# A change to a kernel

A Trainium2 kernel in raw Bass. Each change is traced through the code before it is run; then its result is given, and at the end why.

## The inputs

From the reference program:

~~~python
D_MODEL = 1024
BATCH = 1
SEQ = 256
DEPTH = 2
DEC_BATCH = 8
DEC_SEQ = 4
PAST_LEN = 2048
PAGE_SIZE = 128
N_A_LAYERS = DEPTH // 2
N_B_LAYERS = DEPTH - N_A_LAYERS
N_DENSE = (DEPTH + 1) // 2
N_MOE = DEPTH // 2
CONV_CH = D_MODEL
CONV_W = 31
HEAD_DIM = 64
N_HEADS = D_MODEL // HEAD_DIM
N_KV_HEADS = 4
GROUP = N_HEADS // N_KV_HEADS
WINDOW = 128
BLOCK = WINDOW
NUM_BUCKETS = 32
MAX_DISTANCE = 128
D_FF = 2816
N_EXPERTS = 8
TOP_K = 2
D_FF_EXPERT = 3584
EPS = 1e-6
kernel_name = 'yoco_conformer_swa_sink_moe_step'
_drawn_inputs = setup_inputs
def setup_inputs(seed: int = 0) -> dict:
    key = jax.random.key(seed)
    ks = iter(jax.random.split(key, 40))
    def nrm(shape, scale):
        return jax.random.normal(next(ks), shape, jnp.float32) * scale
    def gain(shape):
        return 1.0 + nrm(shape, 0.02)
    HD = N_HEADS * HEAD_DIM
    return {
        'x_prompt': nrm((BATCH, SEQ, D_MODEL), 1.0),
        'x_sample': nrm((DEC_BATCH, DEC_SEQ, D_MODEL), 1.0),
        'state_conv': nrm((N_A_LAYERS, DEC_BATCH, CONV_W - 1, CONV_CH), 0.5),
        'cache_k_win': nrm((DEC_BATCH, WINDOW, N_KV_HEADS, HEAD_DIM), 1.0),
        'cache_v_win': nrm((DEC_BATCH, WINDOW, N_KV_HEADS, HEAD_DIM), 1.0),
        'g_conv_norm': gain((N_A_LAYERS, D_MODEL)),
        'w_pw1': nrm((N_A_LAYERS, D_MODEL, 2 * CONV_CH), D_MODEL ** -0.5),
        'b_pw1': nrm((N_A_LAYERS, 2 * CONV_CH), 0.02),
        'w_dw': nrm((N_A_LAYERS, CONV_W, CONV_CH), CONV_W ** -0.5),
        'b_dw': nrm((N_A_LAYERS, CONV_CH), 0.02),
        'g_ln': gain((N_A_LAYERS, CONV_CH)),
        'b_ln': nrm((N_A_LAYERS, CONV_CH), 0.02),
        'w_pw2': nrm((N_A_LAYERS, CONV_CH, D_MODEL), CONV_CH ** -0.5),
        'b_pw2': nrm((N_A_LAYERS, D_MODEL), 0.02),
        'g_kv_norm': gain((D_MODEL,)),
        'w_kv': nrm((D_MODEL, 2 * N_KV_HEADS * HEAD_DIM), D_MODEL ** -0.5),
        'g_k_norm': gain((HEAD_DIM,)),
        'g_attn_norm': gain((N_B_LAYERS, D_MODEL)),
        'w_q': nrm((N_B_LAYERS, D_MODEL, HD), D_MODEL ** -0.5),
        'g_q_norm': gain((N_B_LAYERS, HEAD_DIM)),
        'sinks': nrm((N_B_LAYERS, N_HEADS), 1.0),
        'w_o': nrm((N_B_LAYERS, HD, D_MODEL), HD ** -0.5),
        'rel_bias': nrm((NUM_BUCKETS, N_HEADS), 0.5),
        'g_ffn_norm': gain((N_DENSE, D_MODEL)),
        'w_gate': nrm((N_DENSE, D_MODEL, D_FF), D_MODEL ** -0.5),
        'w_up': nrm((N_DENSE, D_MODEL, D_FF), D_MODEL ** -0.5),
        'w_down': nrm((N_DENSE, D_FF, D_MODEL), D_FF ** -0.5),
        'g_moe_norm': gain((N_MOE, D_MODEL)),
        'w_router': nrm((N_MOE, D_MODEL, N_EXPERTS), D_MODEL ** -0.5),
        'w_e_gate': nrm((N_MOE, N_EXPERTS, D_MODEL, D_FF_EXPERT), D_MODEL ** -0.5),
        'w_e_up': nrm((N_MOE, N_EXPERTS, D_MODEL, D_FF_EXPERT), D_MODEL ** -0.5),
        'w_e_down': nrm((N_MOE, N_EXPERTS, D_FF_EXPERT, D_MODEL), D_FF_EXPERT ** -0.5),
    }
def setup_inputs(seed=0):
    import zlib
    import numpy as np
    out = dict(_drawn_inputs(seed))
    spreads = {}
    factors = {'g_kv_norm': 8.09,
     'g_attn_norm': 27.073,
     'g_q_norm': 35.761,
     'sinks': 18.446,
     'g_ffn_norm': 3.633,
     'b_ln': 2.754,
     'g_moe_norm': 8.0}
    for name, (base, spread) in spreads.items():
        noise = np.random.default_rng([zlib.crc32(name.encode()), seed]).standard_normal(out[name].shape)
        drawn = base * np.exp(spread * noise) if base else spread * noise
        out[name] = __import__('jax').numpy.asarray(drawn.astype(out[name].dtype))
    for name, factor in factors.items():
        out[name] = (out[name] * factor).astype(out[name].dtype)
    return out
~~~

## The kernel

This version passes the check below. Parts that the changes do not touch are left out, as marked.

~~~python
from contextlib import ExitStack
import numpy as np
import concourse.bass as bass
from concourse import mybir
F32 = mybir.dt.float32
F32R = mybir.dt.float32r
I32 = mybir.dt.int32
ALU = mybir.AluOpType
ACT = mybir.ActivationFunctionType
AX = mybir.AxisListType
P = 128
D = 1024
KT_D = D // P
SEQ, NB, DS = 256, 8, 4
NS = NB * DS
T = SEQ + NS
TT = [(0, 128), (128, 128), (256, NS)]
CW = 31
HD, NH, NKV, GR = 64, 16, 4, 4
WIN = 128
# ... lines 21 to 23 left out
EPS = 1e-6
# ... lines 25 to 30 left out
LAND, RING = 6, 4
# ... lines 32 to 38 left out
PE_CHANNELS = [1, 3, 5, 7]
# ... lines 40 to 52 left out
U_V = U_K + 1
U_Q = U_V + 1
# ... lines 55 to 74 left out
def build(nc, io):
    with ExitStack() as ctx:
        def sb(name, shape, dt=F32, stack=ctx):
            return stack.enter_context(nc.sbuf_tensor(name, shape, dt))
        def sem(name):
            return ctx.enter_context(nc.semaphore(name))
        bank = [ctx.enter_context(nc.psum_tensor(f"bank{i}", [P, 512], F32)) for i in range(8)]
        STAT, MEAN = bank[7], bank[6]
        land = [sb(f"land{i}", [P, UNIT]) for i in range(LAND)]
        w_hi = [sb(f"w_hi{i}", [P, UNIT], F32R) for i in range(RING)]
        w_lo = [sb(f"w_lo{i}", [P, UNIT], F32R) for i in range(RING)]
# ... lines 86 to 88 left out
        sq = sb("sq", [P, 2, T])
        stats = sb("stats", [P, 2, T])
        sd, rr = stats[:, 0, :], stats[:, 1, :]
        raw = sb("raw", [P, RAW, T])
        g_q8 = sb("g_q8", [P, 1])
        phases = [0]
        def phase(*tensors):
            phases[0] += 1
            with ExitStack() as stack:
                return [sb(f"{n}_{phases[0]}", s, dt, stack) for n, s, dt in tensors]
        conv_mem = phase(("H_hi", [P, KT_D, T], F32R), ("H_lo", [P, KT_D, T], F32R),
                         ("gate_s", [P, 2, T], F32), ("Up", [P, KT_D, SEQ + CW - 1], F32),
                         ("Us", [P, KT_D, NB, DS + CW - 1], F32), ("C", [P, KT_D, T], F32),
                         ("win", [P, NB, DS, CW], F32), ("odd", [P, SEQ], F32), ("w_dw", [P, KT_D, CW], F32),
                         ("diag", [P, len(GROUPS), TAPS, P], F32), ("relb", [NREL, NH], F32),
                         ("buckets", [NREL, RLEN], F32), ("rb", [NH, RLEN], F32))
        H_hi, H_lo, gate_s, Up, Us, C, win, odd, w_dw, diag, relb, buckets, rb = conv_mem
        _, _, gate_f, A_hi, A_lo = phase(
            ("H_hi", [P, KT_D, T], F32R), ("H_lo", [P, KT_D, T], F32R), ("gate_f", [P, 2, T], F32),
            ("A_hi", [P, FH + 1, T], F32R), ("A_lo", [P, FH + 1, T], F32R))
# ... lines 109 to 120 stand in the diff
        bias_c = raw_flat[:, 1024:1024 + WIN]
        bias_n = small[:, 0, 28:28 + DS]
        r_tok = small[:, 1, 28:31]
        pTc = sq[:].rearrange("p a t -> p (a t)")[:, 0:512]
        pTn = stats[:].rearrange("p a t -> p (a t)")[0:NS, 0:512]
        moe = [("d_hi0", [P, UNIT], F32R), ("d_hi1", [P, UNIT], F32R),
# ... lines 127 to 132 left out
        (d_hi0, d_hi1, d_lo0, d_lo1, oe_hi, oe_lo, pick, PT, tok, slot_row, slot_gate, next_gate, slot_of, gate_of, lg, rt,
         cmp_, top, trips, xe_hi, xe_lo, xt, silu_g, he, heT_hi, heT_lo) = phase(
            *moe, ("xe_hi", [P, D], F32R), ("xe_lo", [P, D], F32R), ("xt", [SLOTS, D], F32),
            ("silu_g", [P, CH], F32), ("he", [SLOTS, CH], F32), ("heT_hi", [P, CH], F32R), ("heT_lo", [P, CH], F32R))
        Hm, H_tok, zero_row = phase(*moe, ("Hm", [P, KT_D, T], F32), ("H_tok", [P, 3, D], F32),
# ... lines 138 to 142 left out
        def c(name):
            return con[:, CON[name][0]:CON[name][1]]
        ident = c("ident")
        router = vec[:, VEC["router"][0]:VEC["router"][1]].rearrange("p (k e) -> p k e", k=KT_D)
        landed = [sem(f"landed{i}") for i in range(LAND)]
        hi_done = sem("hi_done")
        split = sem("split")
        used = sem("used")
        d_hi_done = sem("d_hi_done")
        d_split = sem("d_split")
        d_used = sem("d_used")
        in_vec, in_con, in_rel, in_state = (sem(n) for n in ("in_vec", "in_con", "in_rel", "in_state"))
        in_x = [sem(f"in_x{i}") for i in range(4)]
        sq_ready, sq_summed, sd_ready, rr_ready = (sem(n) for n in
                                                   ("sq_ready", "sq_summed", "sd_ready", "rr_ready"))
        raw_ready, h_hi_ready = sem("raw_ready"), sem("h_hi_ready")
        h_ready = [sem("h_ready_even"), sem("h_ready_odd")]
        dve_seq = sem("dve_seq")
        rel_sum, rb_ready, rb_stored = sem("rel_sum"), sem("rb_ready"), sem("rb_stored")
        sig_ready, u_ready, up_zero = sem("sig_ready"), sem("u_ready"), sem("up_zero")
        diag_ready, diag_used, cv_done, cp_ready = (sem(n) for n in ("diag_ready", "diag_used", "cv_done", "cp_ready"))
        in_dw, cs_ready = (sem(n) for n in ("in_dw", "cs_ready"))
        c_ready, mean_ready, xc_ready, ln_ready = (
            sem(n) for n in ("c_ready", "mean_ready", "xc_ready", "ln_ready"))
        pw2_done, x_conv = sem("pw2_done"), sem("x_conv")
        g_scaled, silu_ready, a_raw, a_hi_ready, a_ready = (
            sem(n) for n in ("g_scaled", "silu_ready", "a_raw", "a_hi_ready", "a_ready"))
        down_done, x_ffn = sem("down_done"), sem("x_ffn")
        kq_done, kq_sq, kq_ms, kq_sd, kq_ready = (
            sem(n) for n in ("kq_done", "kq_sq", "kq_ms", "kq_sd", "kq_ready"))
        v_done, v_ready, in_kc, in_vc = sem("v_done"), sem("v_ready"), sem("in_kc"), sem("in_vc")
        in_bias = [sem("in_bias0"), sem("in_bias1")]
        sc_done, s_ready, nm_ready, es_arg, p_ready, pn_ready = (
            sem(n) for n in ("sc_done", "s_ready", "nm_ready", "es_arg", "p_ready", "pn_ready"))
# ... lines 177 to 182 stand in the diff
        hm_ready, lg_done, lg_ready, htok_done, htok_ready, ex_ready, sel_ready, pos_done, route_ready = (
            sem(n) for n in ("hm_ready", "lg_done", "lg_ready", "htok_done", "htok_ready", "ex_ready",
                             "sel_ready", "pos_done", "route_ready"))
        h_stored, rt_inverse, htok_scaled, rows_placed, rows_ready, gates_ready, xt_ready, oe_hi_ready, zero_made, pick_zero, zero_stored, rows_seen, gate_kept = (
            sem(n) for n in ("h_stored", "rt_inverse", "htok_scaled", "rows_placed", "rows_ready", "gates_ready",
                             "xt_ready", "oe_hi_ready", "zero_made", "pick_zero",
                             "zero_stored", "rows_seen", "gate_kept"))
        P_ready, gathered, xe_hi_ready, xe_ready, PT_done, PT_ready = (
            sem(n) for n in ("P_ready", "gathered", "xe_hi_ready", "xe_ready", "PT_done", "PT_ready"))
        esilu_ready, he_ready, heT_done, heT_hi_ready, heT_ready = (
            sem(n) for n in ("esilu_ready", "he_ready", "heT_done", "heT_hi_ready", "heT_ready"))
        oe_ready, y_done, y_added = (
            sem(n) for n in ("oe_ready", "y_done", "y_added"))
        stored, conv_stored, kv_stored = sem("stored"), sem("conv_stored"), sem("kv_stored")
# ... lines 197 to 200 left out
        owner = [i for i in range(len(STEPS)) for _ in range(TURNS[i + 1] - TURNS[i])]
        OUT_STEPS = [i for i, _step in enumerate(STEPS) if _step is None or _step[0] % 2 == 1]
        FIRST_UNITS = [(0, 0), (0, 1), (1, 0), (1, 1)]
        def sample_out(rows, ng, i):
            return bank[6][rows, 256 * ng:256 * ng + 256].rearrange("p (b i g t) -> p i g b t", b=NB, i=2, g=GR)[:, i]
        def sample_rows(dst, rows, ng):
            return dst[rows, GR * ng:GR * ng + GR, SEQ:T].rearrange("p g (b t) -> p g b t", b=NB)
# ... lines 208 to 210 left out
        def probs(s):
            w = (STEPS[s][1] + 1) * P
            if P_HOME[s] == 2:
                return P3[:, :, 0:w]
            return S[:, P_HOME[s], 0:GR * w].rearrange("p (g s) -> p g s", g=GR)
# ... lines 216 to 222 left out
        def _(sp):
# ... lines 224 to 260 left out
        def _(pe):
# ... lines 262 to 387 left out
            for t in range(2):
# ... lines 389 to 392 left out
                last.then_inc(kq_done, 1)
            pe.wait_ge(kq_done, 2)
            pe.sem_inc(used, 1)
            def head_mean(i):
                pe.wait_ge(kq_sq, i + 1)
                if i >= 2:
                    pe.wait_ge(kq_sd, i - 1)
                pe.matmul(bank[4 + i % 2][:, 0:T], c("mean_head"), sq[:, i % 2, :], start=True,
                          stop=True).then_inc(kq_ms, 1)
            pe.wait_ge(split, U_V + 1)
            for i, (t0, nt) in enumerate(TT):
                for k in range(KT_D):
                    a = k * 256
                    last = mm3(bank[2 + i // 2][0:nt, 256 * (i % 2):256 * (i % 2) + 256],
                               H(k, t0, t0 + nt), (w_hi[U_V % RING][:, a:a + 256], w_lo[U_V % RING][:, a:a + 256]),
                               k == 0, k == KT_D - 1)
                if i < 2:
                    head_mean(i)
            last.then_inc(v_done, 1)
            pe.wait_ge(v_done, 1)
            pe.sem_inc(used, 1)
            pe.wait_ge(rr_ready, 4)
# ... lines 415 to 420 stand in the diff
                pe.wait_ge(kq_copied, t + 1 if t < 2 else max(2, t - 1))
                if t == 2:
                    pe.wait_ge(v_ready, 1)
                for k in range(KT_D):
                    if t == 0:
                        wait_h(4, k)
                    last = mm3(bank[t % 4][:, 0:T], wblock(n, KT_D * (t % 2) + k), G(k),
                               k == 0, k == KT_D - 1)
                last.then_inc(kq_done, 1)
                if t % 2:
# ... lines 431 to 443 stand in the diff
                        pair, half = divmod(b, 2)
                        at = (WIN + NS) * (pair % 2)
                        out = bank[2 * (s % 2) + pair // 2][64 * half:64 * half + 64, :]
                        for ng in range(2):
                            pe.matmul(out[:, at:at + WIN], QZ[:, ng, b, :], KC[:, ng, b, 0:WIN],
                                      start=(ng == 0), stop=(ng == 1))
                        for ng in range(2):
                            last = pe.matmul(out[:, at + WIN:at + WIN + NS], QZ[:, ng, b, :], K[:, ng, SEQ:T],
                                             start=(ng == 0), stop=(ng == 1))
# ... lines 453 to 455 left out
                ng, i = divmod(n, 2)
                rows = slice(HD * i, HD * i + HD)
                for g in range(GR):
                    q = Q[rows, GR * ng + g, P * b:P * b + P]
                    if b == 0:
                        last = pe.matmul(bank[2 * (s % 2)][:, P * g:P * g + P], q, K[rows, ng, 0:P],
                                         start=True, stop=True)
                    else:
                        last = pe.matmul(bank[2 * (s % 2) + g // 2][:, 2 * P * (g % 2):2 * P * (g % 2) + 2 * P],
                                         q, K[rows, ng, 0:2 * P], start=True, stop=True)
# ... lines 466 to 472 stand in the diff
                for m in range(TURNS[s], TURNS[s + 1]):
                    kb = m - TURNS[s]
                    if m >= 2:
                        pe.wait_ge(pT_ready, m - 1)
                    for g in range(GR):
                        out = bank[4 + m % 2][:, P * g:P * g + P]
                        if STEPS[s] is None:
                            src = SS[:, g, 0:WIN] if kb == 0 else SS[:, g, WIN:WIN + NS]
                            last = pe.transpose(out if kb == 0 else out[0:NS, :], src, ident)
                        else:
                            last = pe.transpose(out, probs(s)[:, g, P * kb:P * kb + P], ident)
                    last.then_inc(pT_done, 1)
            def attend(s):
                if STEPS[s] is None:
# ... lines 487 to 489 left out
                    for ng in range(2):
                        out = bank[6][:, 256 * ng:256 * ng + 256]
                        pe.matmul(out, V[0:NS, 2, P * ng:P * ng + P],
                                  pTn.rearrange("p (b n r) -> p b n r", b=NB, n=2)[:, :, ng, :], start=True, stop=False)
                        for b in range(NB):
                            a = 64 * b + 32 * ng
                            last = pe.matmul(out[:, 32 * b:32 * b + 32], VC[:, b, P * ng:P * ng + P],
                                             pTc[:, a:a + 32], start=False, stop=(b == NB - 1))
                    last.then_inc(pv_done, 1)
# ... lines 499 to 504 stand in the diff
                    m = TURNS[s] + kb
                    pe.wait_ge(pT_ready, m + 1)
                    last = pe.matmul(bank[6 + b][HD * i:HD * i + HD, :], V[:, kb, HD * n:HD * n + HD],
# ... lines 508 to 514 stand in the diff
                if s + 2 < len(STEPS):
                    scores(s + 2)
                if s >= 1:
                    attend(s - 1)
                turn_probs(s)
            attend(len(STEPS) - 1)
            def route_sums(k):
# ... lines 522 to 526 left out
                for i, (t0, nt) in enumerate(TT):
                    last = pe.matmul(STAT[0:nt, i:i + 1], sq[:, k % 2, t0:t0 + nt], c("mean_d")[:, 0:1],
# ... lines 529 to 666 left out
        def _(act):
# ... lines 668 to 670 left out
            def hi_to(m):
                nonlocal n_hi
                while n_hi < min(m, DENSE):
                    n = n_hi
                    act.wait_ge(landed[n % LAND], 16 * (n // LAND + 1))
                    if n >= RING:
                        act.wait_ge(used, n - RING + 1)
                    cols = DOWN_LAST * P if n in (U_DOWN[0] + DOWN_UNITS - 1, U_DOWN[1] + DOWN_UNITS - 1) else UNIT
                    act.copy(w_hi[n % RING][:, 0:cols], land[n % LAND][:, 0:cols]).then_inc(hi_done, 1)
                    n_hi += 1
            def square(q, src, k):
                if KT_D * q + k >= 2:
                    act.wait_ge(sq_summed, KT_D * q + k - 1)
                act.activation(sq[:, k % 2, :], src[:, k, :], ACT.Square).then_inc(sq_ready, 1)
            def root(q):
                act.wait_ge(sq_summed, KT_D * (q + 1))
                act.activation(sd[:], STAT[:, 0:T], ACT.Sqrt, bias=c("eps")).then_inc(sd_ready, 1)
            def h_hi(a, k, dst):
                m = h_number(a, k)
                act.wait_ge(raw_ready, m + 1)
                act.copy(dst[:, k, :], raw[:, m % RAW, :]).then_inc(h_hi_ready, 1)
# ... lines 692 to 700 left out
            def diagonals(m, g):
                if m >= 1:
                    act.wait_ge(diag_used, len(GROUPS) * (m - 1) + g + 1)
                for w in GROUPS[g]:
                    act.activation(diag[:, g, w - GROUPS[g][0], :], ident, ACT.Identity,
                                   scale=w_dw[:, PE_CHANNELS[m], w:w + 1]).then_inc(diag_ready, 1)
            def conv_out(m):
                act.wait_ge(cv_done, m + 1)
                act.activation(C[:, PE_CHANNELS[m], 0:SEQ], bank[4 + m % 2][:, 0:SEQ], ACT.Identity,
                               bias=v("b_dw", PE_CHANNELS[m])).then_inc(cp_ready, 1)
# ... lines 711 to 714 left out
            for j in range(KT_D):
# ... lines 716 to 719 left out
                act.activation(gate_s[:, j % 2, :], bank[2 * (j % 2) + 1][:, 0:T], ACT.Sigmoid,
                               bias=v("b_g", j)).then_inc(sig_ready, 1)
# ... lines 722 to 734 left out
            for k in range(KT_D):
# ... lines 736 to 738 left out
                act.activation(raw[:, m % RAW, :], C[:, k, :], ACT.Silu, bias=v("b_ln", k)).then_inc(raw_ready, 1)
# ... lines 740 to 771 left out
            act.dma_start(KC[:], io["kc"]).then_inc(in_kc, 16)
            act.dma_start(VC[:], io["vc"]).then_inc(in_vc, 16)
            hi_to(U_K + RING)
            def head_copy(i):
                act.wait_ge(kq_done, i + 1)
                act.copy(K[:, i, :] if i < 2 else Q[:, i - 2, :], bank[i if i < 2 else (i - 2) % 4][:, 0:T]).then_inc(kq_copied, 1)
            def head_square(i):
                src = K[:, i, :] if i < 2 else Q[:, i - 2, :]
                act.wait_ge(kq_scaled, i + 1)
                if i >= 2:
                    act.wait_ge(kq_ms, i - 1)
                act.activation(sq[:, i % 2, :], src, ACT.Square).then_inc(kq_sq, 1)
            def head_root(i):
                act.wait_ge(kq_ms, i + 1)
                if i >= 2:
                    act.wait_ge(kq_ready, i - 1)
                act.activation(raw[:, 2 + i % 2, :], bank[4 + i % 2][:, 0:T], ACT.Sqrt, bias=c("eps")).then_inc(kq_sd, 1)
            head_copy(0)
            head_copy(1)
            head_square(0)
            head_square(1)
            act.wait_ge(h_ready[0], 5 * KT_D // 2)
            act.wait_ge(h_ready[1], 5 * KT_D // 2)
            head_root(0)
            head_root(1)
            act.wait_ge(rt_done, 1)
            act.copy(r_tok[:, 0:2], bank[6][:, 0:2])
            act.copy(r_tok[0:NS, 2:3], bank[6][0:NS, 2:3]).then_inc(rt_ready, 1)
            act.wait_ge(rt_ready, 1)
            for i, (t0, nt) in enumerate(TT):
                last = act.activation(V[0:nt, i, :], bank[2 + i // 2][0:nt, 256 * (i % 2):256 * (i % 2) + 256],
# ... lines 803 to 819 stand in the diff
                for g in range(GR):
                    if STEPS[s] is None:
                        part = SS[:, g, :]
                    else:
                        part = probs(s)[:, g, :]
                    act.activation(part, part, ACT.Exp, bias=sm[:, 4 + g:5 + g], accum_out=sm[:, 8 + g:9 + g])
                act.wait_ge(es_arg, s + 1)
                act.activation(sm[:, 16:20], sm[:, 12:16], ACT.Exp).then_inc(p_ready, 1)
                if STEPS[s] in ((0, 1), (1, 1)):
                    n = STEPS[s][0]
                    act.wait_ge(s_ready, s + 1)
                    act.dma_start(bias[:, n], toeplitz(GR * (n + 2), GR, P, P - 1, 2 * P)).then_inc(in_bias[n], 16)
            def o_hi(s):
                act.wait_ge(pv_done, s + 1)
                if STEPS[s] is None:
                    for ng in range(2):
                        for i in range(2):
                            rows = slice(HD * i, HD * i + HD)
                            last = act.copy(sample_rows(H_hi, rows, ng), sample_out(rows, ng, i))
                else:
                    n, b = STEPS[s]
                    ng = n // 2
                    last = act.copy(H_hi[:, GR * ng:GR * ng + GR, P * b:P * b + P],
                                    bank[6 + b][:, :].rearrange("p (g q) -> p g q", g=GR))
# ... lines 844 to 846 left out
            for s in range(len(STEPS)):
# ... lines 848 to 851 left out
                for m in range(TURNS[s], TURNS[s + 1]):
                    act.wait_ge(pT_done, m + 1)
                    if m >= 2:
                        act.wait_ge(pv_done, owner[m - 2] + 1)
                    if STEPS[s] is not None:
                        act.copy(pT[:, m % 2, :], bank[4 + m % 2][:, :]).then_inc(pT_ready, 1)
                    elif m == TURNS[s]:
                        act.copy(pTc, bank[4 + m % 2][:, :]).then_inc(pT_ready, 1)
# ... lines 860 to 866 stand in the diff
                            act.dma_start(dst[64 * two:64 * two + 64, :],
                                          bass.AP(tensor=io["rel_rows"].tensor, offset=first,
                                                  ap=[[per_head, NH], [RLEN - 1, DS], [1, cols]])).then_inc(in_bias_s, 16)
            o_hi(len(STEPS) - 1)
            def expert_hi(trip, ch, j):
                u = 3 * ch + j
                act.wait_ge(landed[(DENSE + u) % LAND], trip * (16 * UPE // LAND) + 16 * ((DENSE + u) // LAND + 1))
                if j < 2:
                    n = DENSE + 2 * ch + j
                    act.wait_ge(used, trip * (2 * NCH) + n - RING + 1)
                    act.copy(w_hi[n % RING][:], land[(DENSE + u) % LAND][:]).then_inc(hi_done, 1)
# ... lines 878 to 880 left out
            def h_tok(h):
# ... lines 882 to 886 left out
                for i, (t0, nt) in enumerate(TT):
                    if h == 0:
                        act.copy(H_tok[0:nt, i, 0:512], bank[4 + i][0:nt, :]).then_inc(htok_ready, 1)
                    else:
                        act.activation(H_tok[0:nt, i, 512:1024], bank[4 + i][0:nt, :], ACT.Identity,
                                       scale=rt[0:nt, i:i + 1]).then_inc(htok_ready, 1)
# ... lines 893 to 900 left out
            act.activation(rt[:], STAT[:, 0:3], ACT.Sqrt, bias=c("eps")).then_inc(sd_ready, 1)
# ... lines 902 to 922 left out
            with act.Fori(0, n_trips) as trip:
# ... lines 924 to 954 left out
                for h in range(2):
                    act.activation(oe_hi[:, 512 * h:512 * h + 512], bank[2 + h][:, :], ACT.Identity,
                                   scale=slot_gate[:, 0:1]).then_inc(oe_hi_ready, 1)
# ... lines 958 to 960 left out
        def _(dve):
            count = [0]
            def seq(ins):
                count[0] += 1
                ins.then_inc(dve_seq, 1)
                dve.wait_ge(dve_seq, count[0])
            n_lo = 0
            def lo_to(m):
                nonlocal n_lo
                while n_lo < min(m, DENSE):
                    n = n_lo
                    cols = DOWN_LAST * P if n in (U_DOWN[0] + DOWN_UNITS - 1, U_DOWN[1] + DOWN_UNITS - 1) else UNIT
                    dve.wait_ge(hi_done, n + 1)
                    dve.tensor_tensor(w_lo[n % RING][:, 0:cols], land[n % LAND][:, 0:cols],
                                      w_hi[n % RING][:, 0:cols].bitcast(F32), ALU.subtract).then_inc(split, 1)
                    n_lo += 1
            def inverse_root(q):
                dve.wait_ge(sd_ready, q + 1)
                dve.reciprocal(rr[:], sd[:]).then_inc(rr_ready, 1)
# ... lines 980 to 985 left out
            def gained(a, gain, k):
                m = h_number(a, k)
                dve.wait_ge(h_ready[m % 2], m // 2 - 1)
                dve.tensor_scalar(raw[:, m % RAW, :], X[:, k, :], v(gain, k), None, ALU.mult).then_inc(raw_ready, 1)
# ... lines 990 to 995 left out
            for k in range(KT_D):
# ... lines 997 to 999 left out
                dve.scalar_tensor_tensor(out=raw[:, m % RAW, :], in0=X[:, k, :], scalar=v("g_conv", k), in1=rr[:],
                                         op0=ALU.mult, op1=ALU.mult).then_inc(raw_ready, 1)
# ... lines 1002 to 1006 left out
            def tap(j, w):
# ... lines 1008 to 1016 left out
                else:
                    dve.wait_ge(dve_seq, tap_done[w % 2])
                    ins = dve.scalar_tensor_tensor(out=acc, in0=x, scalar=w_dw[:, j, w:w + 1], in1=acc,
# ... lines 1020 to 1023 left out
                if w == CW - 1:
                    dve.wait_ge(dve_seq, count[0])
                    dve.tensor_tensor(C[:, j, 0:SEQ], C[:, j, 0:SEQ], odd[:], ALU.add).then_inc(c_ready, 1)
            def sample_conv(j):
# ... lines 1028 to 1035 left out
                dve.tensor_scalar(out, out, v("b_dw", j), None, ALU.add).then_inc(cs_ready, 1)
# ... lines 1037 to 1039 left out
            for j in range(KT_D):
# ... lines 1041 to 1047 left out
                dve.scalar_tensor_tensor(out=Up[:, j, CW - 1:CW - 1 + SEQ], in0=bank[2 * (j % 2)][:, 0:SEQ],
                                         scalar=v("b_a", j), in1=gate_s[:, j % 2, 0:SEQ],
                                         op0=ALU.add, op1=ALU.mult).then_inc(u_ready, 1)
# ... lines 1051 to 1070 left out
            for k in range(KT_D):
                dve.scalar_tensor_tensor(out=C[:, k, :], in0=C[:, k, :], scalar=v("g_ln", k), in1=rr[:],
                                         op0=ALU.mult, op1=ALU.mult).then_inc(ln_ready, 1)
            for k in range(1, KT_D, 2):
                h_lo_odd(1, k, H_hi, H_lo)
            for d in range(KT_D):
                dve.wait_ge(pw2_done, d + 1)
                dve.scalar_tensor_tensor(out=X[:, d, :], in0=bank[d % 4][:, 0:T], scalar=v("b_pw2", d),
                                         in1=X[:, d, :], op0=ALU.add, op1=ALU.add).then_inc(x_conv, 1)
# ... lines 1080 to 1088 left out
            for half in range(2):
                for i in range(FH):
# ... lines 1091 to 1094 left out
                    dve.tensor_tensor(gate_f[:, f % 2, :], bank[2 * (f % 2)][:, 0:T], rr[:],
                                      ALU.mult).then_inc(g_scaled, 1)
# ... lines 1097 to 1104 left out
                    dve.tensor_tensor(raw[:, f % RAW, :], gate_f[:, f % 2, :], bank[2 * (f % 2) + 1][:, 0:T],
                                      ALU.mult).then_inc(a_raw, 1)
                for d in range(KT_D):
# ... lines 1108 to 1112 left out
                    dve.tensor_tensor(X[:, d, :], sd[:], X[:, d, :], ALU.add).then_inc(x_ffn, 1)
                    if half == 1:
# ... lines 1115 to 1119 left out
                        if d >= 1:
                            h_lo_odd(4, d - 1, G_hi, G_lo)
                if half == 0:
                    lo_to(U_GU[1] + 3)
            h_lo_odd(4, KT_D - 1, G_hi, G_lo)
            inverse_root(3)
            lo_to(U_K + RING)
            def head_norm(i, out, gain):
                dve.wait_ge(kq_sd, i + 1)
                seq(dve.reciprocal(raw[:, i % 2, :], raw[:, 2 + i % 2, :]))
                dve.scalar_tensor_tensor(out=out, in0=out, scalar=gain, in1=raw[:, i % 2, :],
                                         op0=ALU.mult, op1=ALU.mult).then_inc(kq_ready, 1)
            dve.wait_ge(h_ready[0], 5 * KT_D // 2)
            dve.wait_ge(h_ready[1], 5 * KT_D // 2)
            head_norm(0, K[:, 0, :], v("g_k"))
            head_norm(1, K[:, 1, :], v("g_k"))
            lo_to(U_V + RING)
            dve.wait_ge(in_kc, 16)
# ... lines 1138 to 1147 stand in the diff
                if STEPS[s] is None:
                    dve.wait_ge(in_bias_s, 64)
                    own = c("own_new").rearrange("p (a b t) -> p a b t", a=4, b=NB)
                    seq(dve.tensor_tensor(bias_o[:], own, bias_n.unsqueeze(1).unsqueeze(1).to_broadcast([P, 4, NB, DS]), ALU.add))
                    for h in range(2):
                        src = bank[2 * (s % 2) + h][:, 0:2 * (WIN + NS)].rearrange("p (a s) -> p a s", a=2)
                        dve.tensor_tensor(SS[:, 2 * h:2 * h + 2, 0:WIN], src[:, :, 0:WIN],
                                          bias_c.unsqueeze(1).to_broadcast([P, 2, WIN]), ALU.add)
                        last = dve.tensor_tensor(SS[:, 2 * h:2 * h + 2, WIN:WIN + NS], src[:, :, WIN:WIN + NS],
                                                 bias_o[:, 2 * h:2 * h + 2].rearrange("p a b t -> p a (b t)"), ALU.add)
                    last.then_inc(s_ready, 1)
                    dve.wait_ge(s_ready, s + 1)
                    seq(dve.tensor_reduce(sm[:, 0:4], SS[:], AX.X, ALU.max))
                    seq(dve.tensor_scalar(sm[:, 0:4], sm[:, 0:4], v("sink_row"), None, ALU.max))
                    dve.tensor_scalar(sm[:, 4:8], sm[:, 0:4], -1.0, None, ALU.mult).then_inc(nm_ready, 1)
                    dve.wait_ge(nm_ready, s + 1)
                    dve.tensor_scalar(sm[:, 12:16], sm[:, 4:8], v("sink_row"), None, ALU.add).then_inc(es_arg, 1)
                    return
                n, b = STEPS[s]
                w = (b + 1) * P
# ... lines 1168 to 1178 stand in the diff
                                      AX.X, ALU.max))
                seq(dve.tensor_tensor(sm[:, 0:4], sm[:, 0:4], v("sinks", GR * n, GR), ALU.max))
                dve.tensor_scalar(sm[:, 4:8], sm[:, 0:4], -1.0, None, ALU.mult).then_inc(nm_ready, 1)
                dve.tensor_tensor(sm[:, 12:16], v("sinks", GR * n, GR), sm[:, 0:4],
                                  ALU.subtract).then_inc(es_arg, 1)
            def normalise(s):
                sm = small[:, s % 2, :]
                dve.wait_ge(p_ready, s + 1)
                seq(dve.tensor_tensor(sm[:, 20:24], sm[:, 8:12], sm[:, 16:20], ALU.add))
                seq(dve.reciprocal(sm[:, 20:24], sm[:, 20:24]))
                for g in range(GR):
                    if STEPS[s] is None:
                        part = SS[:, g, :]
                    else:
                        part = probs(s)[:, g, :]
                    last = dve.tensor_scalar(part, part, sm[:, 20 + g:21 + g], None, ALU.mult)
                last.then_inc(pn_ready, 1)
            def o_lo(s):
                dve.wait_ge(o_hi_ready, OUT_STEPS.index(s) + 1)
                if STEPS[s] is None:
                    for ng in range(2):
                        for i in range(2):
                            rows = slice(HD * i, HD * i + HD)
                            last = dve.tensor_tensor(sample_rows(H_lo, rows, ng), sample_out(rows, ng, i),
                                                     sample_rows(H_hi, rows, ng).bitcast(F32), ALU.subtract)
                else:
                    n, b = STEPS[s]
                    ng = n // 2
                    last = dve.tensor_tensor(H_lo[:, GR * ng:GR * ng + GR, P * b:P * b + P],
                                             bank[6 + b][:, :].rearrange("p (g q) -> p g q", g=GR),
                                             H_hi[:, GR * ng:GR * ng + GR, P * b:P * b + P].bitcast(F32),
                                             ALU.subtract)
                last.then_inc(o_ready, 1)
            soft_args(0)
            for s in range(len(STEPS)):
                if s + 1 < len(STEPS):
# ... lines 1215 to 1221 stand in the diff
            lo_to(DENSE)
            def expert_lo(trip, ch, j):
                n, slot = DENSE + 2 * ch + j, (DENSE + 3 * ch + j) % LAND
                dve.wait_ge(hi_done, trip * (2 * NCH) + n + 1)
                dve.tensor_tensor(w_lo[n % RING][:], land[slot][:], w_hi[n % RING][:].bitcast(F32),
# ... lines 1227 to 1233 left out
            seq(dve.tensor_reduce(top[:, 13:14], c("before"), AX.X, ALU.add))
            for i, (t0, nt) in enumerate(TT):
                dve.tensor_scalar(tok[:, i, 0:1], top[:, 13:14], float(T - t0 - (P - 1)), None, ALU.add)
            for d in range(KT_D):
                dve.wait_ge(wo_done, d + 1)
                dve.tensor_tensor(X[:, d, :], bank[d % 4][:, 0:T], X[:, d, :], ALU.add).then_inc(x_attn, 1)
                dve.wait_ge(x_attn, d + 1)
                dve.tensor_scalar(Hm[:, d, :], X[:, d, :], v("g_moe", d), None, ALU.mult).then_inc(hm_ready, 1)
# ... lines 1242 to 1245 left out
            dve.reciprocal(rt[:], rt[:]).then_inc(rt_inverse, 1)
# ... lines 1247 to 1282 left out
            def slot_row_of(n, src):
                dve.wait_ge(rows_placed, n)
                dve.tensor_copy(next_gate[:], src[:, 1:2]).then_inc(gate_kept, 1)
                dve.tensor_scalar(slot_row[:], src[:, 0:1], -1.0, float(T), ALU.mult, ALU.add).then_inc(rows_ready, 1)
# ... lines 1287 to 1302 left out
            def add_back(trip, k, src=bank[7]):
                dve.wait_ge(y_done, trip * KT_D + k + 1)
                dve.tensor_tensor(X[:, k, :], src[:, 0:T], X[:, k, :], ALU.add).then_inc(y_added, 1)
# ... lines 1306 to 1310 left out
            def gated(trip, ch):
                dve.wait_ge(esilu_ready, trip * NCH + ch + 1)
                dve.tensor_tensor(he[:], silu_g[:], bank[ch % 2][:, CH:2 * CH], ALU.mult).then_inc(he_ready, 1)
# ... lines 1314 to 1319 left out
            with dve.Fori(0, n_trips) as trip:
# ... lines 1321 to 1354 left out
                for h in range(2):
                    dve.wait_ge(oe_hi_ready, trip * 2 + h + 1)
                    dve.scalar_tensor_tensor(out=oe_lo[:, 512 * h:512 * h + 512], in0=bank[2 + h][:, :],
                                             scalar=slot_gate[:, 0:1], in1=oe_hi[:, 512 * h:512 * h + 512].bitcast(F32),
                                             op0=ALU.mult, op1=ALU.subtract).then_inc(oe_ready, 1)
# ... lines 1360 to 1367 left out
        def _(pool):
# ... lines 1369 to 1381 left out
            pool.dma_start(bass.AP(tensor=io["rel_rows"].tensor, offset=0,
                                   ap=[[per_head, NH], [RLEN, P], [1, RLEN]]),
                           rb[:].unsqueeze(1).to_broadcast([NH, P, RLEN])).then_inc(rb_stored, 16)
            pool.wait_ge(u_ready, KT_D)
            pool.dma_start(io["conv_p"], Up[:, :, SEQ:SEQ + CW - 1]).then_inc(conv_stored, 16)
            pool.dma_start(io["conv_s"], Us[:]).then_inc(conv_stored, 16)
            h_lo_even(1, range(0, KT_D, 2), H_hi, H_lo)
            h_lo_even(2, range(0, KT_D, 2), G_hi, G_lo)
            for f in range(FT):
                pool.wait_ge(a_hi_ready, f + 1)
                pool.tensor_tensor(A_lo[:, f % (FH + 1), :], raw[:, f % RAW, :],
                                   A_hi[:, f % (FH + 1), :].bitcast(F32), ALU.subtract).then_inc(a_ready, 1)
# ... lines 1394 to 1412 stand in the diff
            pool.dma_start(io["k_p"], K[:, :, P:2 * P]).then_inc(kv_stored, 16)
            pool.dma_start(io["k_s"], KC[:]).then_inc(kv_stored, 16)
            pool.dma_start(io["v_p"], V[:, 1, :]).then_inc(kv_stored, 16)
            pool.dma_start(bass.AP(tensor=io["v_s"].tensor, offset=(WIN - DS) * 256,
                                   ap=[[WIN * 256, NB], [256, DS], [1, 256]]), V[0:NS, 2, :]).then_inc(kv_stored, 16)
# ... lines 1418 to 1426 left out
            for i, (t0, nt) in enumerate(TT):
                pool.wait_ge(htok_ready, i + 1)
                pool.tensor_scalar(H_tok[0:nt, i, 0:512], H_tok[0:nt, i, 0:512], rt[0:nt, i:i + 1], None,
                                   ALU.mult).then_inc(htok_scaled, 1)
# ... lines 1431 to 1542 left out
~~~

## The check

Each version is built for the chip and then run in the instruction-level simulator with its race detector on. The run must end, and the outputs must be finite and agree with the reference within bounds. A version can fail by a data race, a semaphore race, a deadlock, NaN or inf, wrong values, a read of memory that it has not written, or a refusal by the build. The simulator fills memory that was never written with NaN and refuses most reads of bytes that still belong to an earlier tile. The race detector takes semaphore waits and drains, with what follows from them, as order. Queue order serves between TensorE's matmuls and transposes, except in the row-tile case below; on another engine it does not order a compute instruction's write after an earlier compute instruction's read, whatever the distance. It also counts as data races, when nothing orders them, two engines on one PSUM bank and 32-partition quadrant, reads included; two matmuls from different row tiles of one tiling mode into one bank and quadrant; and two Pool instructions in which different Q7 cores both read or both write the same 16 partitions, the cores being counted from each operand's start partition. A wait on an engine's compute instruction covers its earlier compute instructions. Most reads of SBUF or PSUM bytes last written under another tensor's name are refused, padding included.

## Change 1, to the kernel above

~~~diff
--- before.py
+++ after.py
@@ -109,12 +109,13 @@
         attn = [("H_hi", [P, KT_D, T], F32R), ("H_lo", [P, KT_D, T], F32R),
                 ("Q", [P, KT_D, T], F32), ("K", [P, 2, T], F32), ("V", [P, 3, 256], F32),
                 ("KC", [P, 2, NB, WIN + DS], F32), ("VC", [WIN, NB, 256], F32),
-                ("small", [P, 2, 32], F32)]
-        _, _, Q, K, V, KC, VC, small, G_hi, G_lo = phase(
+                ("small", [P, 2, 32], F32), ("q_scale", [P, 2, 2, 2 * GR], F32), ("q_scale_s", [P, KT_D, NS], F32),
+                ("eps_tok", [P, 2], F32), ("eps_col", [P, NS], F32)]
+        _, _, Q, K, V, KC, VC, small, q_scale, q_scale_s, eps_tok, eps_col, G_hi, G_lo = phase(
             *attn, ("G_hi", [P, KT_D, T], F32R), ("G_lo", [P, KT_D, T], F32R))
         bias, S, pT, SS, bias_o = phase(
             *attn, ("bias", [P, 2, GR, 2 * P], F32), ("S", [P, 2, GR * 2 * P], F32),
-            ("pT", [P, 2, 512], F32), ("SS", [P, 4, WIN + NS], F32), ("bias_o", [P, 4, NB, DS], F32))[8:]
+            ("pT", [P, 2, 512], F32), ("SS", [P, 4, WIN + NS], F32), ("bias_o", [P, 4, NB, DS], F32))[12:]
         P3 = phase(("H_hi", [P, KT_D, T], F32R), ("heads_done", [P, GR, T], F32), ("P3", [P, GR, T], F32))[2]
         raw_flat = raw[:].rearrange("p a t -> p (a t)")
         QZ = raw_flat[:, 0:16 * 64].rearrange("p (n b r) -> p n b r", n=2, b=NB)
@@ -177,6 +178,8 @@
         pT_done, pT_ready, pv_done, o_hi_ready, o_ready = (
             sem(n) for n in ("pT_done", "pT_ready", "pv_done", "o_hi_ready", "o_ready"))
         kq_copied = sem("kq_copied")
+        eps_ready, q_ms, q_root, qs_sum, qs_root, qs_ready = (
+            sem(n) for n in ("eps_ready", "q_ms", "q_root", "qs_sum", "qs_root", "qs_ready"))
         qz_zero, kq_scaled, rt_done, rt_ready = (sem(n) for n in ("qz_zero", "kq_scaled", "rt_done", "rt_ready"))
         qz_ready, kc_ready, in_bias_s = sem("qz_ready"), sem("kc_ready"), sem("in_bias_s")
         wo_done, x_attn = sem("wo_done"), sem("x_attn")
@@ -415,6 +418,16 @@
             for i, (t0, nt) in enumerate(TT):
                 last = pe.matmul(bank[6][0:nt, i:i + 1], rr[:, t0:t0 + nt], c("mean_head")[:, 0:1], start=True, stop=True)
             last.then_inc(rt_done, 1)
+            def query_means(t):
+                ng, g = divmod(t, GR)
+                pe.wait_ge(kq_sq, 2 + t + 1)
+                if t == 0:
+                    pe.wait_ge(rt_ready, 1)
+                for b in range(2):
+                    pe.matmul(bank[6 + ng][:, 2 * GR * b + 2 * g:2 * GR * b + 2 * g + 2], sq[:, t % 2, P * b:P * b + P],
+                              c("mean_head")[:, 0:P:HD], start=True, stop=True)
+                pe.matmul(bank[6 + ng][:, 64 + NS * g:64 + NS * g + NS], c("mean_head"), sq[:, t % 2, SEQ:T],
+                          start=True, stop=True).then_inc(q_ms, 1)
             for t in range(KT_D):
                 n = U_Q + t // 2
                 pe.wait_ge(split, n + 1)
@@ -431,13 +444,11 @@
                     pe.wait_ge(kq_done, 2 + t + 1)
                     pe.sem_inc(used, 1)
                 if t >= 1:
-                    head_mean(2 + t - 1)
-            head_mean(2 + KT_D - 1)
+                    query_means(t - 1)
+            query_means(KT_D - 1)
             def scores(s):
                 if s >= 2:
                     pe.wait_ge(s_ready, s - 1)
-                if s == 4:
-                    pe.wait_ge(kq_ready, 2 + KT_D)
                 if STEPS[s] is None:
                     pe.wait_ge(qz_ready, 1)
                     for b in range(NB):
@@ -466,7 +477,7 @@
                 last.then_inc(sc_done, 1)
             def turn_probs(s):
                 if s == 0:
-                    pe.wait_ge(kq_sd, 2 + KT_D)
+                    pe.wait_ge(kq_sd, 2)
                     for _ in range(FILL):
                         pe.matmul(bank[4][:, 0:256], ident, con[:, 0:256], start=True, stop=True)
                 pe.wait_ge(pn_ready, s + 1)
@@ -499,6 +510,9 @@
                     return
                 n, b = STEPS[s]
                 i = n % 2
+                if s < 2:
+                    pe.wait_ge(q_root, 4)
+                    pe.wait_ge(qs_sum, 2)
                 if n == 2:
                     pe.wait_ge(o_ready, 3 if b == 0 else 2)
                 for kb in range(b + 1):
@@ -508,7 +522,7 @@
                                      pT[:, m % 2, :], start=(kb == 0), stop=(kb == b))
                 last.then_inc(pv_done, 1)
             pe.wait_ge(kq_copied, 2 + KT_D)
-            pe.wait_ge(kq_ready, 2 + GR)
+            pe.wait_ge(kq_ready, 2)
             scores(0)
             scores(1)
             for s in range(len(STEPS)):
@@ -803,17 +817,29 @@
                                       ACT.Identity, scale=r_tok[0:nt, i:i + 1])
             last.then_inc(v_ready, 1)
             hi_to(U_V + RING)
+            def query_copy(t):
+                act.wait_ge(kq_done, 2 + t + 1)
+                if t < 2:
+                    act.wait_ge(kq_ms, t + 1)
+                else:
+                    act.wait_ge(q_ms, t - 1)
+                act.activation(sq[:, t % 2, :], bank[t % 4][:, 0:T], ACT.Square).then_inc(kq_sq, 1)
+                act.activation(Q[:, t, :], bank[t % 4][:, 0:T], ACT.Identity, scale=g_q8[:, 0:1]).then_inc(kq_copied, 1)
             for t in range(KT_D):
-                head_copy(2 + t)
-                if t >= 1:
-                    head_root(2 + t - 1)
-                head_square(2 + t)
+                query_copy(t)
                 if t < KT_D - 2:
                     hi_to(U_Q + t // 2 + RING)
             act.wait_ge(rb_stored, 16)
             for n in range(2):
                 act.dma_start(bias[:, n], toeplitz(GR * n, GR, P, P - 1, 2 * P)).then_inc(in_bias[n], 16)
-            head_root(2 + KT_D - 1)
+            act.wait_ge(q_ms, KT_D)
+            act.wait_ge(eps_ready, 2)
+            for ng in range(2):
+                for b in range(2):
+                    act.activation(q_scale[:, b, ng, :], bank[6 + ng][:, 2 * GR * b:2 * GR * b + 2 * GR], ACT.Sqrt,
+                                   bias=eps_tok[:, b:b + 1]).then_inc(q_root, 1)
+            act.wait_ge(qs_sum, 2)
+            act.activation(q_scale_s[:], q_scale_s[:], ACT.Sqrt).then_inc(qs_root, 1)
             def exps(s):
                 sm = small[:, s % 2, :]
                 act.wait_ge(nm_ready, s + 1)
@@ -860,7 +886,7 @@
                     else:
                         act.copy(pTn, bank[4 + m % 2][0:NS, :]).then_inc(pT_ready, 1)
                 if s == 0:
-                    act.wait_ge(kq_ready, 2 + KT_D)
+                    act.wait_ge(kq_ready, 2)
                     per_head = P * RLEN
                     for two in range(2):
                         for dst, first, cols in ((bias_c, P - 1, WIN), (bias_n, 2 * P - 1, DS)):
@@ -1138,10 +1164,20 @@
             dve.wait_ge(kq_ready, 2)
             dve.tensor_copy(KC[:, :, :, WIN:WIN + DS],
                             K[:, :, SEQ:T].rearrange("p n (b t) -> p n b t", b=NB)).then_inc(kc_ready, 1)
-            for t in range(KT_D - 1):
-                head_norm(2 + t, Q[:, t, :], g_q8[:])
-                if t < KT_D - 2:
-                    lo_to(U_Q + t // 2 + RING)
+            dve.wait_ge(rt_ready, 1)
+            seq(dve.reciprocal(eps_tok[:], r_tok[:, 0:2]))
+            dve.scalar_tensor_tensor(out=eps_tok[:], in0=eps_tok[:], scalar=EPS, in1=eps_tok[:],
+                                     op0=ALU.mult, op1=ALU.mult).then_inc(eps_ready, 1)
+            dve.scalar_tensor_tensor(out=eps_col[:], in0=sd[:, SEQ:T], scalar=EPS, in1=sd[:, SEQ:T],
+                                     op0=ALU.mult, op1=ALU.mult).then_inc(eps_ready, 1)
+            lo_to(U_Q + (KT_D - 3) // 2 + RING)
+            dve.wait_ge(eps_ready, 2)
+            dve.wait_ge(q_root, 4)
+            seq(dve.reciprocal(q_scale[:], q_scale[:]))
+            for ng in range(2):
+                dve.tensor_tensor(q_scale_s[:, GR * ng:GR * ng + GR, :],
+                                  bank[6 + ng][:, 64:64 + GR * NS].rearrange("p (g t) -> p g t", g=GR),
+                                  eps_col[:].unsqueeze(1).to_broadcast([P, GR, NS]), ALU.add).then_inc(qs_sum, 1)
             def soft_args(s):
                 sm = small[:, s % 2, :]
                 dve.wait_ge(sc_done, s + 1)
@@ -1168,11 +1204,12 @@
                 dve.wait_ge(in_bias[n % 2], 16 * (n // 2 + 1))
                 if P_HOME[s] in P_HOME[:s]:
                     dve.wait_ge(pT_done, TURNS[max(q for q in range(s) if P_HOME[q] == P_HOME[s]) + 1])
-                for h in range(b + 1):
-                    gs = GR // (b + 1)
-                    last = dve.tensor_tensor(probs(s)[:, gs * h:gs * h + gs, :],
-                                             bank[2 * (s % 2) + h][:, :].rearrange("p (g s) -> p g s", g=gs),
-                                             bias[:, n % 2, gs * h:gs * h + gs, 2 * P - w:2 * P], ALU.add)
+                ng, i = divmod(n, 2)
+                for g in range(GR):
+                    h, a = divmod(g * w, 512)
+                    last = dve.scalar_tensor_tensor(out=probs(s)[:, g, :], in0=bank[2 * (s % 2) + h][:, a:a + w],
+                                                    scalar=q_scale[:, b, ng, 2 * g + i:2 * g + i + 1],
+                                                    in1=bias[:, n % 2, g, 2 * P - w:2 * P], op0=ALU.mult, op1=ALU.add)
                 last.then_inc(s_ready, 1)
                 dve.wait_ge(s_ready, s + 1)
                 seq(dve.tensor_reduce(sm[:, 0:4], probs(s),
@@ -1215,7 +1252,8 @@
                     soft_args(s + 1)
                 normalise(s)
                 if s == 0:
-                    head_norm(2 + KT_D - 1, Q[:, KT_D - 1, :], g_q8[:])
+                    dve.wait_ge(qs_root, 1)
+                    dve.reciprocal(q_scale_s[:], q_scale_s[:]).then_inc(qs_ready, 1)
                 if s - 1 in OUT_STEPS:
                     o_lo(s - 1)
             o_lo(len(STEPS) - 1)
@@ -1394,19 +1432,21 @@
             h_lo_even(3, range(KT_D), H_hi, H_lo)
             pool.dma_start(io["v_s"][:, 0:WIN - DS, :].rearrange("b s n -> s b n"), io["vc"][DS:WIN, :, :]).then_inc(kv_stored, 16)
             pool.wait_ge(rr_ready, 4)
-            for i in range(2 + KT_D):
-                dst = K[:, i, :] if i < 2 else Q[:, i - 2, :]
+            for i in range(2):
                 pool.wait_ge(kq_copied, i + 1)
-                pool.tensor_tensor(dst, dst, rr[:], ALU.mult).then_inc(kq_scaled, 1)
-            pool.wait_ge(kq_ready, 2 + KT_D)
+                pool.tensor_tensor(K[:, i, :], K[:, i, :], rr[:], ALU.mult).then_inc(kq_scaled, 1)
+            pool.wait_ge(kq_ready, 2)
             pool.memset(QZ, 0.0).then_inc(qz_zero, 1)
             pool.wait_ge(qz_zero, 1)
+            pool.wait_ge(qs_ready, 1)
             for ng in range(2):
                 for i in range(2):
                     rows = slice(HD * i, HD * i + HD)
                     a = (2 * ng + i) * GR * DS
-                    last = pool.tensor_copy(QZ[rows, ng, :, a:a + GR * DS].rearrange("p b (g t) -> p b g t", g=GR),
-                                            sample_rows(Q, rows, ng).rearrange("p g b t -> p b g t"))
+                    last = pool.tensor_tensor(QZ[rows, ng, :, a:a + GR * DS].rearrange("p b (g t) -> p b g t", g=GR),
+                                              sample_rows(Q, rows, ng).rearrange("p g b t -> p b g t"),
+                                              q_scale_s[rows, GR * ng:GR * ng + GR, :].rearrange(
+                                                  "p g (b t) -> p b g t", b=NB), ALU.mult)
             last.then_inc(qz_ready, 1)
             pool.wait_ge(kc_ready, 1)
             pool.wait_ge(v_ready, 1)
~~~

### Trace

1. Hunks, in order.
 - `attn` gains `q_scale` (128 B a partition), `q_scale_s` (1024 B), `eps_tok` (8 B) and `eps_col` (128 B). `G_*` and `bias`, `S`, `pT`, `SS`, `bias_o` shift up, and the slice becomes `[12:]`.
 - Six semaphores are added.
 - PE: `query_means` into banks 6 and 7 replaces `head_mean(2..9)`. The `s == 4` wait goes, the `kq_sd` wait drops to 2, `attend` waits on `q_root` and `qs_sum`, and the `kq_ready` wait is 2.
 - ACT: `query_copy` squares PSUM and stores Q times `g_q8`; four roots into `q_scale`, one in place on `q_scale_s`. The DMA wait on `kq_ready` becomes 2.
 - DVE: eps terms, reciprocals, and `soft_args` as a per-group scale-and-add.
 - Pool: scales K only; QZ is a product with `q_scale_s`.

2. Layout. `attn` was 18432+9216+2304+3072+8448+8192+256 = 49920 B, so the new tensors lie at 49920 to about 51208. Does an earlier phase still use those bytes? The FFN phase has 18432+2304+2·13824 = 48384 B (FH = 11), which ends below. The conv phase has `win` at 47808 to 51776, dead once the convolution is done. `G_lo` now ends at 69664; `diag` starts at 53792 and holds 31 taps of 512 B or more if it covers `CW`, so it ends no lower than 69664 and `rb` is not reached. TAPS is left out. From `Q` to `eps_col` all used names are of phase 3, so none of these is mixed; `[12:]` skips the twelve common entries.

3. Space. The bias phase grows from 73472 to about 74760 B. With 2048-column units (16 blocks of 128), `land` plus the ring take 114688 B. `raw`, `con` and `vec` widths are left out, so the total cannot be formed. Rough guesses for them put the sum a little below 208 KiB. This stays a risk, not a finding.

4. The algebra. Old Q is q·r·g/sqrt(mean(q²)r² + eps), which equals q·g/sqrt(mean(q²) + eps/r²). `eps_tok` = EPS·(1/r)² from `r_tok[:, 0:2]`; `eps_col` = EPS·sd². Both match, since rr = 1/sd.

5. Indices. `c("mean_head")[:, 0:P:HD]` picks columns 0 and 64, so tile g, half i lands at column 8b+2g+i of bank 6+ng. The root copies those eight to `q_scale[:, b, ng, :]`, and the read is `2 * g + i` with `ng, i = divmod(n, 2)`. Head n, g uses tile 4ng+g and rows 64i, the same. In scores, b = 0 puts g at column 128g of one bank: `divmod(g*128, 512)` gives (0, 128g). For b = 1, g = 3 gives (1, 256), as PE writes it. Sample means occupy columns 64 to 191, apart from 0 to 15. Each matmul is its own start/stop group, so cleared bits lose no sum.

6. `sq` reuse. `query_copy(0)` waits `kq_ms` 1 and `query_copy(1)` waits 2, so the K means are done. t = 2 waits `q_ms` 1 and t = 7 waits 6, which is `query_means(5)`, the last reader of slot 1. PE waits `kq_sq` t+3; two squares plus eight give 10. Closed.

7. Banks 0 to 3. PE at t = 4 waits `kq_copied` 3, the increment on the second ACT read of bank 0, which covers the Square. Scores wait `kq_copied` 10.

8. Banks 6 and 7. Bank 6 held the `rt` columns; `query_means(0)` waits `rt_ready` 1. Bank 7 is STAT; its last reader, `root(3)`, precedes `rr_ready` 4, which PE waited on. ACT reads after `q_ms` 8, DVE after `q_root` 4. Could `attend(0)` write while DVE reads? It waits `q_root` 4 and `qs_sum` 2. The sample branch returns before those waits. Could it come first? A sample step at index 0 or 1 would block the preceding version: PE `scores` waits `qz_ready`, which needed the last head norm, placed after `soft_args(1)`. So `attend(0)` is a prompt step and its waits protect all later ones.

9. Banks 4 and 5. Now only `head_root(0)` and `head_root(1)` read them; `kq_sd` 2 is enough for the fill matmuls.

10. The removed Q norms. `raw` slots 0 to 3 are read by DVE until `kq_ready` 2. The `QZ` memset waits on that, and Pool's own older `raw` reads are covered because DVE waited both `h_ready` at 20 first. `bias_c` lies in `raw[3]` and is written by DMA after `kq_ready` 2. `pTc` overwrites `sq` after ACT waited `q_ms` 8. `pTn` overwrites `sd`, whose DVE read precedes `eps_ready` 2.

11. `g_q8` is now read by ACT. Its writer is left out. Whichever engine wrote it, DVE read it before; in this version ACT has waited on later instructions of DVE (`split`-driven chain) and Pool (`h_ready`, `kq_scaled`), so an early write is covered.

12. Progress of units. PE needs `split` U_Q+4 for t = 6. DVE runs `lo_to(U_V+RING)`, i.e. U_Q+3, then the eps work, then `lo_to(U_Q+2+RING)`, the same final bound as before. DVE waits `rt_ready`, set before the query loop. ACT at t = 4 takes unit U_Q+RING+1, needing `used` U_Q+2, given after PE's t = 3 and before its `query_means(2)`. No cycle.

13. Tail of the chain. ACT: `q_ms` 8, `eps_ready` 2, four roots, `qs_sum` 2, `qs_root`, then `exps(0)`. DVE: `q_root`, two sums, `soft_args(0)`, `soft_args(1)`, `normalise(0)`, `qs_root`, `qs_ready`. Pool then makes QZ. PE issues `scores(2)` at s = 0; were it the sample step, `qz_ready` needs only DVE and ACT work on steps 0 and 1. No cycle.

14. DVE read after write: `eps_tok` goes through `seq`, `q_scale` too, and `eps_col` through `dve.wait_ge(eps_ready, 2)`. The in-place root on `q_scale_s` is after `qs_sum` 2.

15. Pool product. Q was written by ACT and Pool no longer waits `kq_copied` past 2. It waits `qs_ready`, which follows `qs_root`, which follows every `query_copy`. The operands start on partition 0 or 64 together, all in SBUF. They have three free dims; `o_lo` already gives `tensor_tensor` such a PSUM view. The memset before is waited by `qz_zero`.

16. Operand rules. `scalar_tensor_tensor` has one PSUM input, one SBUF input and a `[P, 1]` scalar, all from partition 0. The Trainium skill's VectorE/PSUM limit of one PSUM tensor input is kept.

17. Weighing. No race, cycle or wrong index was found. The riskiest new access is DVE's read of banks 6 and 7 beside the first attend; `pe.wait_ge(qs_sum, 2)` closes it. What remains is the unseen space total and unseen phase overlaps. The forecast is a pass.

Verdict before the run: it passes the check (chance of passing: 82 in 100).

### Result

The version passed the check. It also gave the right result on a Trainium2 chip.

## Why change 1 passed

A near version failed with a data race:

~~~text
PsumBankConflict: PSUM bank conflict (core 0): Activation READ(bank6) and the earlier DVE READ(bank6) both use PSUM bank 6, partitions 0-31, and nothing orders them: the earlier instruction is DVE instruction #390 and engine Activation is only synchronized with DVE instructions through #387.
Prior Instruction I-7776 : DVE TensorTensor wait:S[q_ms]>=8 out=[dt.float32@q_scale_s_3_set:[[256, 128], [1, 128]]] in=[dt.float32@bank6_set+64:[[512, 128], [1, 128]], dt.float32@eps_col_3_set:[[32, 128], [0, 4], [1, 32]]] op=AluOpType.add  update:S[qs_sum]++1
[cut]
~~~

From that version to this one:

~~~diff
--- before.py
+++ after.py
@@ -1173,11 +1173,10 @@
             lo_to(U_Q + (KT_D - 3) // 2 + RING)
             dve.wait_ge(eps_ready, 2)
+            dve.wait_ge(q_root, 4)
+            seq(dve.reciprocal(q_scale[:], q_scale[:]))
             for ng in range(2):
-                dve.wait_ge(q_ms, KT_D)
                 dve.tensor_tensor(q_scale_s[:, GR * ng:GR * ng + GR, :],
                                   bank[6 + ng][:, 64:64 + GR * NS].rearrange("p (g t) -> p g t", g=GR),
                                   eps_col[:].unsqueeze(1).to_broadcast([P, GR, NS]), ALU.add).then_inc(qs_sum, 1)
-            dve.wait_ge(q_root, 4)
-            seq(dve.reciprocal(q_scale[:], q_scale[:]))
             def soft_args(s):
                 sm = small[:, s % 2, :]
~~~

Banks 6 and 7 could have broken most easily. Each holds the token means in columns 0 to 15, which ACT's four roots read, and the sample means in columns 64 to 191, which DVE's two additions read. Different columns do not help. The check counts two engines on one PSUM bank and quadrant as a race, reads included, and the PSUM page says such read pairs raise a collision on trn2.

`dve.wait_ge(q_root, 4)` now stands before both `dve.tensor_tensor` reads. The fourth `q_root` comes from ACT's last root, on bank 7, and a wait on it covers the earlier ones, so ACT has left both banks. ACT's later use in `o_hi` follows `pv_done`, and `attend` waits for `qs_sum` 2 before the first bank 6 or 7 write.

In the near version the additions waited for `dve.wait_ge(q_ms, KT_D)` and DVE's own `eps_ready` 2, but not for ACT's roots: the `q_root` wait came after them. ACT's roots start from the same `q_ms` 8. The message shows this: the DVE TensorTensor with `wait:S[q_ms]>=8` reads `bank6_set+64`, and Activation is synchronized with DVE only through #387, not #390. The Activation instruction itself is cut from the message; it is likely a root on `bank[6 + ng]` with ng = 0.

Before the change, the query means went to banks 4 and 5 and only ACT read them there.

The trace in hindsight. The forecast was right. Step 8 decided it: "ACT reads after `q_ms` 8, DVE after `q_root` 4" states the order that the near version lacked. It did not spell out that two reads conflict, and step 17 named the neighbouring hazard with `attend` as the riskiest access. Step 2 rested on FH = 11 and an unseen TAPS, step 3 on an unseen UNIT and rough widths, step 11 on an unseen writer of `g_q8`. The build and the clean run settle the space total of step 3, and the check found no fault from the overlaps of step 2 or the `g_q8` write of step 11.

To carry over. When a change makes a second engine read a PSUM bank, look for a wait on the first engine's last read of that bank, even if both only read and their columns are disjoint; a shared wait on the producing matmul orders neither against the other.
